# A change to a kernel

A Trainium2 kernel in raw Bass. Each change is traced through the code before it is run; then its result is given, and at the end why.

## The inputs

From the reference program:

~~~python
D_MODEL = 2048
BATCH = 1
SEQ = 256
DEPTH = 1
CHUNK = 64
N_MIXERS = 4
CONV_KERNEL = 31
LN_EPS = 1e-5
RWKV_HEAD_DIM = 64
RWKV_HEADS = D_MODEL // RWKV_HEAD_DIM
DECAY_LORA = 96
AAA_LORA = 96
GATE_LORA = 256
GN_EPS = 64e-5
SHORT_KERNEL = 3
FOX_HEAD_DIM = 128
FOX_HEADS = D_MODEL // FOX_HEAD_DIM
Q_BLOCK = 128
D_FF = 4 * D_MODEL
RMS_EPS = 1e-6
D_MIX = D_MODEL
D_POOL = D_MIX // 2
POOL_WINDOWS = (2, 4, 8, 16)
N_POOL_GROUPS = len(POOL_WINDOWS)
POOL_GROUP = D_POOL // N_POOL_GROUPS
D_ATTN = D_MIX - D_POOL
N_HEADS = 8
HEAD_DIM = D_ATTN // N_HEADS
IDX_HEADS = 16
IDX_DIM = 64
INDEXER_SCALE = (IDX_HEADS * IDX_DIM) ** -0.5
MAX_TOPK = 256
N_BUCKETS = 32
MAX_DISTANCE = 128
PEER_HEADS = 8
PEER_KEYS = 128
N_EXPERTS = PEER_KEYS * PEER_KEYS
PEER_QDIM = 256
PEER_HALF = PEER_QDIM // 2
PEER_TOPK = 16
PEER_CHUNK = 128
ALPHA = (2 * DEPTH) ** 0.25
BETA = (8 * DEPTH) ** -0.25
NEG_INF = -1e30
D_IN = sum(SPLIT_SIZES)
_drawn_inputs = setup_inputs
def setup_inputs(seed=0):
    out = dict(first_inputs(seed))
    for name, value in second_inputs(seed + 1).items():
        if name != "x":
            out[name + "_2"] = value
    return out
def setup_inputs(seed=0):
    import zlib
    import numpy as np
    out = dict(_drawn_inputs(seed))
    spreads = {}
    factors = {'norm1_g': 3.041,
     'cc_b_in': 3.117,
     'cc_ln_g': 2.944,
     'cc_ln_b': 3.298,
     'ln2_b_2': 2.79,
     'norm2_g': 3.358,
     'cc_dw_b': 3.354,
     'cc_b_out': 3.996}
    for name, (base, spread) in spreads.items():
        noise = np.random.default_rng([zlib.crc32(name.encode()), seed]).standard_normal(out[name].shape)
        drawn = base * np.exp(spread * noise) if base else spread * noise
        out[name] = __import__('jax').numpy.asarray(drawn.astype(out[name].dtype))
    for name, factor in factors.items():
        out[name] = (out[name] * factor).astype(out[name].dtype)
    return out
~~~

## The kernel

This version passes the check below. Parts that the changes do not touch are left out, as marked.

~~~python
from contextlib import ExitStack
import concourse.bass as bass
from concourse import mybir
F32 = mybir.dt.float32
F32R = mybir.dt.float32r
U32 = mybir.dt.uint32
ACT = mybir.ActivationFunctionType
ALU = mybir.AluOpType
AX = mybir.AxisListType.X
P = 128
TOK = 256
NT = TOK // P
D = 2048
KT = D // P
# ... lines 15 to 22 left out
HEADS = 8
# ... lines 24 to 43 left out
G_IN, G_OUT, G_MLP, G_PROJ, G_MIX, G_QRY, G_END = 0, 8, 12, 44, 54, 58, 62
# ... lines 45 to 58 left out
CHUNKS = ((0, 2), (2, 4), (4, 8), (8, 12), (12, 16))
C_ID, C_ONE, C_IOTA, C_CAUSAL, C_CNT, C_HOT, C_ALPHA, C_END = 0, 128, 256, 384, 896, 1920, 2304, 2432
V_N1, V_N2, V_FIN, V_BV, V_BG, V_DWB, V_LNG, V_LNB, V_BOUT, V_L1G, V_L1B, V_PSC, V_END = (
# ... lines 62 to 65 left out
def build(nc, a, out):
    with ExitStack() as ctx:
# ... lines 68 to 77 left out
        X = at("X", o_x, [P, KT, TOK])
# ... lines 79 to 83 left out
        raw = at("raw", o_raw, [P, 4, 4, 512])
# ... lines 85 to 88 left out
        VT = at("VT", o, [P, V_END]); o += V_END * 4
# ... lines 90 to 92 left out
        rstd = at("rstd", o, [P, TOK]); o += TOK * 4
# ... lines 94 to 124 left out
        score = at("score", o_z + 59 * KB + 256, [P, TOK])
# ... lines 126 to 136 left out
        qh = at("qh", o_z, [P, KT // 2, TOK])
# ... lines 138 to 219 left out
        bank = [psum(f"bank{m}") for m in range(4)]
        misc = [psum(f"misc{m}") for m in range(4)]
        x_banks = misc + bank[1:4] + bank[0:1]
        scratch = nc.dram_tensor("bias_rows", [HEADS * P * 384], F32).ap()
# ... lines 224 to 227 left out
        sub_used = sem("sub_used")
        bank_done = sems(*[f"bank_done{m}" for m in range(4)])
        bank_free = sems(*[f"bank_free{m}" for m in range(4)])
# ... lines 231 to 236 left out
        rbB_ok, brow_ps, brow_ok, brow_out = sems("rbB_ok", "brow_ps", "brow_ok", "brow_out")
        conv_step, dve_step, diag_ok, taps_ps = sems("conv_step", "dve_step", "diag_ok", "taps_ps")
        rsq_ok, hidh_ok, hid_ok = sems("rsq_ok", "hidh_ok", "hid_ok")
        NORMS = ("rms1", "lnc", "rms2", "rms3", "ln1")
        n_mean, n_meansb, n_cent, n_sq, n_var, n_eps, n_root, n_out, n_hi, n_op = (
            {n: sem(f"{n}_{what}") for n in NORMS if n[0] == "l" or what in ("out", "hi", "op")
             or n != "rms1" and what in ("mean", "sq", "eps", "root")}
# ... lines 244 to 246 left out
        wt_in, wt2_ok, poolw_in, BT_in, tail_ps, tail_ok = sems("wt_in", "wt2_ok", "poolw_in", "BT_in", "tail_ps", "tail_ok")
        pooled_ok, pool_ps, pm_ok, pm_hi, mix_op = sems("pooled_ok", "pool_ps", "pm_ok", "pm_hi", "mix_op")
        idx_ps, idx_rel, idx_acc = sems("idx_ps", "idx_rel", "idx_acc")
        v_ps, v_ok, lg_ps, lg_ok, cen_ok, exp_ok, prob_ok = sems(
            "v_ps", "v_ok", "lg_ps", "lg_ok", "cen_ok", "exp_ok", "prob_ok")
        pT_ps, pT_ok, att_ps, att_hi, att_lo = sems("pT_ps", "pT_ok", "att_ps", "att_hi", "att_lo")
        subk_in, subT_ps, subT_ok, hn_ps, hn_ok = sems("subk_in", "subT_ps", "subT_ok", "hn_ps", "hn_ok")
        key_ps, key_ok, gcen_ok, gexp_ok, eid_ok = sems(
            "key_ps", "key_ok", "gcen_ok", "gexp_ok", "eid_ok")
        row_in = sems(*[f"row_in{j}" for j in range(RING)])
        row_used, ering_ok, gelu_ok, coef_ok = sems("row_used", "ering_ok", "gelu_ok", "coef_ok")
# ... lines 258 to 263 stand in the diff
            "vhi_ok", "vlo_ok", "ghi_ok", "glo_ok", "piece_used", "vring_ok")
        v_in = part_in + [subk_in]
        alpha_ps, rest_ok, mixed_ok = sems("alpha_ps", "rest_ok", "mixed_ok")
        gb_in, var_ok, rt_ok, y_ok, y_out = sems("gb_in", "var_ok", "rt_ok", "y_ok", "y_out")
        wq_t_in, wq_z_in = poolw_in, wt_in
        turned_ps, turned_ok, pe_dot_ps, pe_dot_ok = cst2_in, brow_out, rows_in, consts_in
        TURNED_PS, TURNED_OK, PE_DOT_PS, PE_DOT_OK = 16, 16, 32, 16 * 11
        rowT = at("rowT", o_t, [P, 2, D])
        turn_banks = (bank[0], bank[1], bank[3], misc[0])
        def pe_dot(n):
            return (bank[2], misc[1], misc[2], misc[3])[(n + 3) % 4][:, 0:P]
# ... lines 275 to 296 left out
        def _(sp):
            def conv_chunk(c, g):
                for half in range(2):
                    sp.dma_start(raw[:, c, :, 256 * half:256 * half + 256],
                                 w_conv[bass.ds(g, 1), :, 4 * c:4 * c + 4, half, :]
                                 .rearrange("o p k n -> (o p) k n")).then_inc(raw_in[c], 16)
            def chunk(c, view, g, G):
                sp.wait_ge(lo_done, G * SUBS + (2 * c + 2 - SUBS))
                sp.dma_start(raw[:, c, :, :], view[bass.ds(g, 1), :, 4 * c:4 * c + 4, :]
                             .rearrange("o p k n -> (o p) k n")).then_inc(raw_in[c], 16)
            sp.dma_start(cst[:, 0:C_CAUSAL], a["table"][:, 0:C_CAUSAL]).then_inc(BT_in, 16)
            for c in range(4):
                cols = slice(c * D // 4, (c + 1) * D // 4)
                sp.dma_start(xnat[:, :, cols], a["x"][0].rearrange("(t p) d -> p t d", p=P)[:, :, cols]
# ... lines 311 to 313 left out
            sp.dma_start(cst[:, C_CAUSAL:C_END], a["table"][:, C_CAUSAL:C_END]).then_inc(cst2_in, 16)
            with sp.Fori(1, G_OUT) as g:
                for c in range(4):
                    sp.wait_ge(lo_done, g * SUBS + (2 * c + 2 - SUBS))
                    conv_chunk(c, g)
            with sp.Fori(0, 4) as g:
                for c in range(4):
                    chunk(c, w_co, g, g + G_OUT)
            with sp.Fori(0, 4) as q:
                for part, view in enumerate((w_1, w_2)):
                    with sp.Fori(0, 4) as g:
# ... lines 325 to 327 left out
            for i, g in enumerate(PROJ_ORDER):
                for c in range(4):
                    chunk(c, w_pr, g, G_PROJ + i)
            with sp.Fori(0, 4) as g:
                for c in range(4):
                    chunk(c, w_mx, g, g + G_MIX)
            for c in range(4):
                chunk(c, w_qr, 0, G_QRY)
            sp.wait_ge(n_var["ln1"], 1)
            sp.dma_start(wq_spare[0][:], w_qr[1, :, 0:8, :]).then_inc(wq_t_in, 16)
            for i in range(1, 3):
                sp.dma_start(wq_spare[i][:], w_qr[1, :, 4 + 4 * i:8 + 4 * i, :]).then_inc(wq_z_in, 16)
            for c in range(4):
# ... lines 341 to 347 stand in the diff
            for i in range(1, 3):
                sp.dma_start(wq_spare[i][:], w_qr[3, :, 4 + 4 * i:8 + 4 * i, :]).then_inc(wq_z_in, 16)
            def value_rows(i, slot):
                sp.dma_start(v_raw[:, slot], w_v[i]
                             ).then_inc(v_in[slot], 16)
            def load_gains():
                sp.wait_ge(glo_ok, KEYS // 2)
                for i, name in enumerate(("ln2_g", "ln2_b")):
                    sp.dma_start(gb[i][:], a[name].broadcast_to([P, D])).then_inc(gb_in, 16)
            sp.wait_ge(row_used, RING + TOK // 2 + HALF + 3 * SHARE)
            value_rows(0, 0)
            sp.wait_ge(row_used, RING + NT * SLOTS)
            for i in range(1, V_SLOTS):
                value_rows(i, i)
            for i in range(V_SLOTS, KEYS):
                if i == KEYS - 8:
                    load_gains()
                sp.wait_ge(piece_used, PIECES * (i - V_SLOTS + 3))
                value_rows(i, i % V_SLOTS)
            for t in range(NT):
                for half in range(2):
                    cols = slice(half * D // 2, (half + 1) * D // 2)
                    sp.wait_ge(y_ok, 2 * t + half + 1)
                    sp.dma_start(out[0, t * P:(t + 1) * P, cols], y[:, t, cols]).then_inc(y_out, 16)
            sp.wait_ge(y_out, 2 * 16 * NT)
        @block.gpsimd
        def _(pool):
            def low_weights(first, end):
                with pool.Fori(first, end) as G:
                    for s in range(SUBS):
                        pool.wait_ge(hi_done, G * SUBS + (s + 1))
                        nc.gpsimd.tensor_tensor(w_lo[:, s % 4], raw[:, s // 2, 2 * (s % 2):2 * (s % 2) + 2, :],
                                                w_hi[:, s % 4].bitcast(F32), ALU.subtract).then_inc(lo_done, 1)
            def centred_and_summed():
                pool.wait_ge(n_meansb["lnc"], 1)
                for first, end in ((0, 4), (4, 8), (8, 12), (12, 14)):
# ... lines 384 to 420 left out
            for t in range(NT):
                pool.wait_ge(bank_done[3], G_END if t else G_QRY)
# ... lines 423 to 475 left out
        def _(pe):
            def group(hi, lo, G, ready, base, step, order, hooks, both=None):
                for s in range(SUBS):
# ... lines 479 to 482 left out
                    for m in range(4):
                        if s == 0:
                            pe.wait_ge(bank_free[m], G + 1)
# ... lines 486 to 498 left out
                        if s == SUBS - 1:
                            last.then_inc(bank_done[m], 1)
                    if s < SUBS - 1:
                        last.then_inc(sub_used, 1)
# ... lines 503 to 510 left out
            for m in range(4):
                pe.sem_inc(bank_free[m], 1)
# ... lines 513 to 517 left out
            def turn_taps():
                pe.wait_ge(rows_in, 32)
                pe.wait_ge(n_out["rms1"], KT)
# ... lines 521 to 529 left out
            pe.wait_ge(BT_in, 16)
# ... lines 531 to 557 left out
            groups(A_hi, A_lo, G_IN, 1, n_op["rms1"], order=swap,
                   hooks={3: bias_rows(0, 3), 4: bias_rows(3, 6), 5: bias_rows(6, HEADS), 6: turn_taps})
            pe.wait_ge(vt_ok, 2)
            def taps(g, n=PE_TAPS, shifted=False):
                pe.wait_ge(brow_ok, HEADS)
                pe.wait_ge(diag_ok, g * (2 * PE_TAPS) + 2 * n)
                for i in range(2):
                    pe.wait_ge(bank_free[2 + i], g + 2)
# ... lines 566 to 572 left out
            def first_tiles():
                pe.wait_ge(zsum_ok, 1)
                nc.tensor.matmul(misc[2][:, TOK:2 * TOK], ones, rstd[:], start=True, stop=True).then_inc(n_mean["lnc"], 1)
            with pe.Fori(1, 7) as g:
                group(A_hi, A_lo, g, n_op["rms1"], 0, 1, swap, {1: lambda: taps(g - 1)})
            group(A_hi, A_lo, 7, n_op["rms1"], 0, 1, swap, {1: lambda: taps(6), 2: first_tiles})
# ... lines 579 to 582 left out
            for m in range(2):
                pe.wait_ge(bank_free[m], 9)
# ... lines 585 to 622 left out
            def tail_columns():
                pe.wait_ge(wt_in, 64)
                pe.wait_ge(n_out["rms3"], 2 * KT)
# ... lines 626 to 687 left out
            def second_logits():
                pe.wait_ge(lg_ok, HEADS)
# ... lines 690 to 692 left out
            def probs_of_block_1():
                pe.wait_ge(v_ok, 2)
                pe.wait_ge(lg_ok, 2 * HEADS)
# ... lines 696 to 714 left out
            def first_sum():
                pe.wait_ge(sum_ok, SHIFT_TILES)
                nc.tensor.matmul(misc[0][:, 0:TOK], ones, mix_sum[:], start=True, stop=True).then_inc(n_mean["ln1"], 1)
            groups(A_hi, A_lo, G_MIX, 3, mix_op, both=A)
            groups(A_hi, A_lo, G_MIX + 3, 1, mix_op, hooks={2: first_sum}, both=A)
            def rest_sum(m):
                pe.wait_ge(bank_free[m], G_QRY + 1)
                return nc.tensor.matmul(misc[2][:, 0:TOK], ones, X[:, SHIFT_TILES + m, :], start=(m == 0), stop=(m == 3))
            def rest_squares(m):
                pe.wait_ge(n_sq["ln1"], 3 + m + 1)
# ... lines 725 to 729 left out
            for m in range(1, 4):
                last = rest_sum(m)
                if m == 3:
                    last.then_inc(n_mean["ln1"], 1)
                rest_squares(m - 1)
            rest_squares(3).then_inc(n_var["ln1"], 1)
# ... lines 736 to 740 left out
            def tokens_turned(first):
                for r in range(first, first + 4):
                    if r >= 4:
                        pe.wait_ge(key_ok, SCORED.index((r % 2, 2 + (r - 4) // 2)) + 1)
                    for i in range(4):
                        t, k = r // 4, 4 * (r % 4) + i
                        last = nc.tensor.transpose(misc[r % 4][:, i * P:(i + 1) * P], X[:, k, t * P:(t + 1) * P], ident)
                    last.then_inc(hn_ps, 1)
            def score(dst, t, first, n):
                for i in range(first, first + n):
# ... lines 751 to 763 stand in the diff
            def key_scores(g):
                def work():
                    pe.wait_ge(bank_free[3], G_QRY + g + 2)
                    pe.wait_ge(hn_ok, 4)
                    if g != 2:
                        pe.wait_ge(key_ok, SCORED.index((1, g - 2) if g == 3 else (1, 0, 1)) + 1)
# ... lines 770 to 788 stand in the diff
                        hooks[s]()
                    if g % 2 == 0:
                        pe.wait_ge(raw_in[s // 2], (G_QRY + 10) * 16)
                    elif s == 0:
                        pe.wait_ge(wq_t_in, 16 + 16 * (g // 2 + 1))
                    elif s == 4:
                        pe.wait_ge(wq_z_in, 64 + 32 * (g // 2 + 1))
                    for m in range(4):
                        if s == 0:
                            pe.wait_ge(bank_free[m], G_QRY + g + 1)
                        for k in range(2):
                            kt = 2 * s + k
                            last = nc.tensor.matmul(bank[m][:, 0:TOK],
                                                    query_weight(g, kt)[:, m * P:(m + 1) * P],
# ... lines 803 to 815 stand in the diff
                queries(g, {2: key_scores(g - 1)})
            key_scores(3)()
            tokens_turned(4)
            pe.sem_inc(quad_ps, 2)
            pe.sem_inc(piece_used, 2 * PIECES)
            def turn_keys(t):
                pe.wait_ge(eid_ok, CHOSEN.index((t, 3)) + 1)
# ... lines 823 to 825 left out
            acc = ((bank[0], bank[1], misc[0]), (bank[2], bank[3], misc[1]))
# ... lines 827 to 835 left out
            def part_tokens(q):
                for c in range(4):
                    pe.wait_ge(hn_ok, 9 + max(4 * q + c - 1, 0))
                    nc.tensor.matmul((bank[2], misc[1])[c % 2][:], pick[:, q, :], hnat[:, 1, 512 * c:512 * c + 512],
                                     start=True, stop=True).then_inc(hn_ps, 1)
            def to_parts(src, at_col, n):
                pe.wait_ge(half_ok, n)
                for q in range(PARTS):
                    last = nc.tensor.matmul(bank[3][:, at_col + q * HALF:at_col + (q + 1) * HALF], pick[:, q, :], src,
# ... lines 845 to 884 left out
            for m in range(4):
                pe.wait_ge(bank_free[m], G_END + 1)
# ... lines 887 to 942 left out
        def _(act):
            def round_sub(G, s, raw_count):
                act.wait_ge(raw_in[s // 2], raw_count)
                if s >= 4:
                    act.wait_ge(sub_used, G * 7 + (s - 3))
                elif s == 3:
                    if not (isinstance(G, int) and G == 0):
                        act.wait_ge(bank_done[3], G)
                elif not (isinstance(G, int) and G == 0):
                    act.wait_ge(sub_used, G * 7 + (s - 2))
                nc.scalar.copy(w_hi[:, s % 4], raw[:, s // 2, 2 * (s % 2):2 * (s % 2) + 2, :]).then_inc(hi_done, 1)
# ... lines 954 to 963 left out
            def squares(n, src, first, end):
                nc.scalar.activation(T[:, first:end, :], src[:, first:end, :], ACT.Square).then_inc(n_sq[n], 1)
# ... lines 966 to 972 left out
            def take_root(n):
                act.wait_ge(n_eps[n], 1)
                nc.scalar.activation(root[:], rstd[:], ACT.Sqrt).then_inc(n_root[n], 1)
            def rms_tiles(n, g, base):
                for m in range(4):
                    k = 4 * g + m
                    act.wait_ge(n_out[n], k + 1)
                    nc.scalar.copy(A_hi[:, k, :], T[:, k, :]).then_inc(n_hi[n], 1)
                    if base + k >= 4:
                        act.wait_ge(ssq_ok, base + k - 3)
                    nc.scalar.activation(xsq[:, m, :], X[:, k, :], ACT.Square).then_inc(n_sq[n], 1)
# ... lines 984 to 1002 left out
            for r in range(8):
                if r == 3:
                    act.wait_ge(vt_ps, 1)
                    nc.scalar.copy(VT[:], bank[0][:, 0:V_END]).then_inc(vt_ok, 1)
# ... lines 1007 to 1015 left out
            def tap_diagonals(g, taps):
                for i in range(2):
                    for j in taps:
                        nc.scalar.activation(diag[:, i, j, :], ident, ACT.Copy,
                                             scale=dwT[:, bass.ds(2 * g + i, 1), j:j + 1].rearrange("p o j -> p (o j)")
                                             ).then_inc(diag_ok, 1)
            def sigmoids(g):
                for i in range(2):
# ... lines 1024 to 1026 left out
                    nc.scalar.activation(sig[:, i, :], bank[i][:, 0:TOK], ACT.Sigmoid,
                                         bias=VT[:, bass.ds(V_BG + i + 2 * g, 1)]).then_inc(bank_free[i], 1)
# ... lines 1029 to 1038 left out
            def bias_rows_out(first, end):
                for h in range(first, end):
                    act.wait_ge(brow_ps, h + 1)
                    nc.scalar.copy(brow[:, h, :], misc[h % 3][:, 0:384]).then_inc(brow_ok, 1)
# ... lines 1043 to 1051 left out
            act.wait_ge(brow_ok, HEADS)
# ... lines 1053 to 1078 left out
            for c, (first, end) in enumerate(CHUNKS):
                act.wait_ge(n_out["lnc"], c + 1)
                for k in range(first, end):
                    nc.scalar.activation(T[:, k, :], Z[:, k, :], ACT.Silu, bias=VT[:, V_LNB + k:V_LNB + k + 1],
                                         scale=VT[:, V_LNG + k:V_LNG + k + 1]).then_inc(silu_ok, 1)
                act.wait_ge(silu_ok, end)
                nc.scalar.copy(B_hi[:, first:end, :], T[:, first:end, :]).then_inc(n_hi["lnc"], 1)
# ... lines 1086 to 1096 left out
            def fold_banks(G):
                for m in range(4):
                    act.wait_ge(bank_done[m], G + 1)
                    act.sem_inc(passed, 1)
                    nc.scalar.copy(fold[:, m, :], bank[m][:, TOK:2 * TOK]).then_inc(fold_ok, 1)
            def mlp_in(q):
                for g in range(4):
# ... lines 1104 to 1106 left out
                    for m in range(4):
                        act.wait_ge(bank_free[m], G + 2)
# ... lines 1109 to 1131 left out
            def small_weights():
                take_root("rms3")
                act.wait_ge(n_op["rms3"], KT)
# ... lines 1135 to 1139 left out
            def mixer_tables():
                act.dma_start(poolw[:], a["pool_w"][0].rearrange("g (c p) n -> p g c n", p=P)).then_inc(poolw_in, 16)
                for h in range(HEADS):
                    first = h * P * 384 + P - 1
                    act.dma_start(BT[:, h, :], scratch[first:first + P * 383].rearrange("(p x) -> p x", x=383)[:, 0:TOK]
                                  ).then_inc(BT_in, 16)
# ... lines 1146 to 1148 left out
            def tail():
                act.wait_ge(tail_ps, 1)
                nc.scalar.copy(kw[:], misc[0][0:IDX_DIM + IDX_HEADS, 0:TOK]).then_inc(tail_ok, 1)
                round_sub(G_PROJ + 2, 3, landed(G_PROJ + 2))
                act.wait_ge(tail_ps, 2)
                act.wait_ge(n_op["rms3"], KT)
                nc.scalar.copy(kidx[:], misc[2][:, 0:TOK]).then_inc(tail_ok, 1)
# ... lines 1156 to 1161 left out
            def pool_scaled():
                for g in range(4):
                    act.wait_ge(pool_ps, g + 1)
                    for o in range(2):
                        nc.scalar.mul(proj[:, 2 * g + o, :], misc[g][:, o * TOK:(o + 1) * TOK],
                                      VT[:, V_PSC + 2 * g + o:V_PSC + 2 * g + o + 1]).then_inc(pm_ok, 1)
# ... lines 1168 to 1170 left out
            def values(i):
                for kb in range(NT):
                    act.wait_ge(v_ps, 2 * i + kb + 1)
                    nc.scalar.copy(vnat[:, kb, 512 * i:512 * i + 512], misc[2 + kb][:]).then_inc(v_ok, 1)
# ... lines 1175 to 1191 left out
            act.wait_ge(bank_done[3], G_MIX)
            for p in range(2):
                act.wait_ge(pm_ok, 4 * p + 4)
                nc.scalar.copy(A_hi[:, 4 * p:4 * p + 4, :], proj[:, 4 * p:4 * p + 4, :]).then_inc(pm_hi, 1)
            values(1)
            for n, (b, i) in enumerate(((1, 0), (0, 0), (1, 1), (0, 1))):
                act.wait_ge(att_ps, n + 1)
                nc.scalar.copy(A_hi[:, 8 + 4 * i:12 + 4 * i, b * P:(b + 1) * P],
                               misc[n][:].rearrange("p (i q) -> p i q", i=4)).then_inc(att_hi, 1)
            load_table(ACT.Sqrt, 3)
            with act.Fori(G_MIX, G_QRY - 1) as G:
                ahead(G, landed(G), landed(G + 1))
            act.dma_start(subk[:], a["peer_subkeys"][0].rearrange("i k d -> k i d")).then_inc(subk_in, 16)
            for s in range(3, SUBS):
                round_sub(G_QRY - 1, s, landed(G_QRY - 1))
                if s == 4:
                    first_mean("ln1", misc[0][:, 0:TOK], misc[0][:, TOK:2 * TOK])
                if s > 4:
                    act.wait_ge(n_cent["ln1"], s - 4)
                    squares("ln1", X, 4 * (s - 5), 4 * (s - 4))
            for m in range(4):
                act.wait_ge(bank_free[m], G_QRY + 1)
                squares("ln1", X, SHIFT_TILES + m, SHIFT_TILES + m + 1)
            rest_of_mean("ln1", misc[2][:, 0:TOK], shift)
            take_root("ln1")
            def query_out(g, m):
                act.wait_ge(bank_done[m], G_QRY + g + 1)
                nc.scalar.copy(qh[:, 4 * (g % 2) + m, :], bank[m][:, 0:TOK]).then_inc(bank_free[m], 1)
# ... lines 1220 to 1229 stand in the diff
                    scores(misc[2 * (g % 2) + t], t, 4 * g, 4)
            def tokens_out(first):
# ... lines 1232 to 1246 stand in the diff
                for m in range(4):
                    query_out(g, m)
            group_scores(3)
            tokens_out(4)
            def hot_quad(t, r, h):
                q, first = 2 * r + (h + 32 * t), 8 * r + 4 * h
                act.wait_ge(quad_ps, q + 1)
                act.sem_inc(passed, 1)
                for k in range(2):
                    for i in range(4):
                        nc.scalar.activation(hot[:, h, k, i, :], cst[:, C_IOTA:C_IOTA + KEYS], ACT.Abs,
                                             bias=neg_key[:, k, bass.ds(first + i, 1)]).then_inc(oh_ok, 1)
                act.wait_ge(oh_ok, 13 * q + 8)
                act.sem_inc(passed, 1)
                nc.scalar.activation(hot[:, h], hot[:, h], ACT.Relu, bias=cst[:, C_IOTA + 1:C_IOTA + 2], scale=-2.0
# ... lines 1262 to 1264 left out
                for i in range(4):
                    nc.scalar.activation(hot[:, h, 0, i, :], hot[:, h, 0, i, :], ACT.Copy,
                                         scale=coefT[:, t, bass.ds(first + i, 1)]).then_inc(oh_ok, 1)
            def weights_out(t, q, r, h):
                act.wait_ge(quad_ps, 2 * r + (h + 8 * q + 32 * t + 3))
                act.sem_inc(passed, 1)
                nc.scalar.copy(wmat[:, t * PARTS + q, :, bass.ds(8 * r + 4 * h, 4)].rearrange("p i n -> p n i"),
# ... lines 1272 to 1280 left out
            def weigh(t, first, end):
                act.wait_ge(row_used, RING + SLOTS * t + end)
                nc.scalar.activation(gelu[:, t, first:end], dots[:, t, first:end], ACT.Gelu).then_inc(gelu_ok, 1)
            def part_gelu(q):
                weigh(1, HALF + q * SHARE, HALF + (q + 1) * SHARE)
            def part_coefT(q):
                act.wait_ge(coefT_ps, 2 + q)
                nc.scalar.copy(coefT[:, 1, q * PART:(q + 1) * PART], misc[2][:, 0:PART]).then_inc(coefT_ok, 1)
            def part_tokens_out(q):
                for c in range(4):
                    act.wait_ge(hn_ps, 8 + 4 * q + c + 1)
                    nc.scalar.copy(hpart[q % 2][:, 512 * c:512 * c + 512], (bank[2], misc[1])[c % 2][:]).then_inc(hn_ok, 1)
            def keys_out(t):
                act.wait_ge(keyT_ps, t + 1)
                nc.scalar.mul(neg_key[:], misc[t][:, 0:2 * P].rearrange("p (s n) -> p s n", s=2), -1.0).then_inc(key_neg_ok, 1)
                if t:
                    nc.scalar.copy(keyT[:], misc[t][:, 0:2 * P].rearrange("p (s n) -> p s n", s=2)).then_inc(keyT_ok, 1)
# ... lines 1298 to 1301 left out
            def value_high(i, cols):
# ... lines 1303 to 1305 left out
                nc.scalar.copy(v_hi[i % 2][:, cols], v_raw[:, i % V_SLOTS, cols]).then_inc(vhi_ok, 1)
            def weights_high(i):
                act.wait_ge(piece_used, PIECES * i + 3)
                nc.scalar.copy(g_hi[:, i % 2].rearrange("p t (q n) -> p (t q) n", q=PARTS), wmat[:, :, i, :]).then_inc(ghi_ok, 1)
            def row_turned_out(n):
                if n >= 2:
                    act.wait_ge(pe_dot_ps, PE_DOT_PS + n - 1)
                for c in range(4):
                    act.wait_ge(turned_ps, TURNED_PS + 4 * n + c + 1)
                    nc.scalar.copy(rowT[:, n % 2, 512 * c:512 * c + 512], turn_banks[c][:]).then_inc(turned_ok, 1)
# ... lines 1316 to 1329 left out
            nc.scalar.copy(coefT[:, 0, :], misc[2][:, 0:P]).then_inc(coefT_ok, 1)
# ... lines 1331 to 1372 left out
            nc.scalar.copy(coef[:, 1, :], misc[3][:, 0:P]).then_inc(coefT_ok, 1)
# ... lines 1374 to 1382 left out
        def _(dve):
            step = Steps(dve, dve_step)
            V = nc.vector
            def over_tiles(tile, n):
                return tile.unsqueeze(1).broadcast_to([P, n, tile.shape[1]])
            def normalise(n, src, sums, pair, scaled, low):
                def less_rest(c):
                    first, end = CHUNKS[c]
                    tiles = src[:, first:end, :]
# ... lines 1392 to 1408 left out
            def reciprocal_root(n, ps, eps, done):
                dve.wait_ge(done, 1)
                V.tensor_scalar(rstd[:], ps[:, 0:TOK], eps, None, ALU.add).then_inc(n_eps[n], 1)
                dve.wait_ge(n_root[n], 1)
                step(V.reciprocal(rstd[:], root[:]))
            def low_part(n, c, src, hi, lo):
                first, end = CHUNKS[c]
                dve.wait_ge(n_hi[n], c + 1)
                V.tensor_tensor(lo[:, first:end, :], src[:, first:end, :], hi[:, first:end, :].bitcast(F32), ALU.subtract
                                ).then_inc(n_op[n], (end - first) // 2)
            def rms_tiles(n, g, gain, base):
                for m in range(4):
                    k = 4 * g + m
                    V.tensor_scalar(T[:, k, :], X[:, k, :], VT[:, gain + k:gain + k + 1], None, ALU.mult
                                    ).then_inc(n_out[n], 1)
# ... lines 1424 to 1511 left out
            def conv_scaled(c):
                first, end = CHUNKS[c]
# ... lines 1514 to 1517 left out
            for g in range(4):
# ... lines 1519 to 1524 left out
                for m in range(4):
                    dve.wait_ge(bank_free[m], G_OUT + g + 2)
                rms_tiles("rms2", g, V_N2, 0)
            def folded(q, G, g, late):
                for m in range(4):
                    dve.wait_ge(fold_ok, q * 32 + (16 * late + 4 * g + m + 1))
                    V.tensor_tensor(sq[:, m, :], bank[m][:, 0:TOK], fold[:, m, :], ALU.add).then_inc(bank_free[m], 1)
            def mlp_in(q):
                for g in range(4):
                    G = q * 8 + (G_MLP + g)
                    folded(q, G, g, 0)
                    for m in range(4):
                        dve.wait_ge(relu_ok, q * 16 + (4 * g + m + 1))
                        V.tensor_tensor(sq[:, m, :], relu[:, m, :], relu[:, m, :], ALU.mult).then_inc(rsq_ok, 1)
# ... lines 1539 to 1544 left out
            def mlp_out(q, last=False):
                for g in range(4):
                    G = q * 8 + (G_MLP + 4 + g)
                    folded(q, G, g, 1)
                    for m in range(4):
                        dve.wait_ge(bank_free[m], G + 2)
# ... lines 1551 to 1565 left out
            def read_out(i):
                G, first = G_PROJ + i, 4 * PROJ_ORDER[i]
                for m in range(4):
                    dve.wait_ge(bank_done[m], G + 1)
                    V.tensor_tensor(proj[:, first + m, :], bank[m][:, 0:TOK], rstd[:], ALU.mult
                                    ).then_inc(bank_free[m], 1)
                for m in range(4):
                    dve.wait_ge(bank_free[m], G + 2)
                dve.sem_inc(proj_ok, 4)
            def accumulate(b, heads, fill, before=0):
                nk = P * (b + 1)
                per = 512 // nk
                for i, h in enumerate(heads):
# ... lines 1579 to 1582 left out
                    V.scalar_tensor_tensor(score[:, 0:nk], misc[n % 4][:, (i % per) * nk:(i % per + 1) * nk],
                                           widx[:, b, h:h + 1], score[:, 0:nk] if before + i else causal(b),
                                           ALU.mult, ALU.add).then_inc(idx_acc, 1)
# ... lines 1586 to 1600 left out
            for k in range(KT):
                V.scalar_tensor_tensor(X[:, k, :], X[:, k, :], VT[:, V_FIN + k:V_FIN + k + 1], misc[3][:, 0:TOK],
                                       ALU.mult, ALU.mult).then_inc(n_out["rms3"], 1)
# ... lines 1604 to 1606 left out
            V.tensor_scalar(widx[:], misc[1][:, 0:TOK].rearrange("p (t n) -> p t n", t=NT)[:, :, IDX_DIM:IDX_DIM + IDX_HEADS],
                            IDX_SCALE, None, ALU.mult).then_inc(tail_ok, 1)
# ... lines 1609 to 1640 left out
            def softmax_in(b, fills):
                nk, l = P * (b + 1), L[b][:]
                per = 512 // nk
                for h in range(HEADS):
                    dve.wait_ge(lg_ps, fills + h // per + 1)
                    V.scalar_tensor_tensor(L[b][:, h, :], misc[h // per][:, (h % per) * nk:(h % per + 1) * nk],
                                           P ** -0.5, BT[:, h, TOK - nk:TOK], ALU.mult, ALU.add).then_inc(lg_ok, 1)
                dve.wait_ge(lg_ok, HEADS * (NT - b))
# ... lines 1649 to 1659 left out
            dve.wait_ge(BT_in, 16 * HEADS + 16)
# ... lines 1661 to 1680 left out
            for g in range(3):
                for m in range(4):
                    dve.wait_ge(bank_done[m], g + (G_MIX + 1))
                    xk = X[:, 4 * g + m, :]
                    step(V.scalar_tensor_tensor(xk, xk, ALPHA, bank[m][:, TOK:2 * TOK], ALU.mult, ALU.add))
                    V.tensor_tensor(xk, bank[m][:, 0:TOK], xk, ALU.add).then_inc(bank_free[m], 1)
                for m in range(4):
                    k = 4 * g + m
                    dve.wait_ge(bank_free[m], g + (G_MIX + 2))
                    if k:
                        dve.wait_ge(sum_ok, k)
                    V.tensor_tensor(mix_sum[:] if k == SHIFT_TILES - 1 else running, X[:, k, :], running, ALU.add
                                    ).then_inc(sum_ok, 1)
            dve.wait_ge(n_meansb["ln1"], 1)
            for p in range(3):
                V.tensor_tensor(X[:, 4 * p:4 * p + 4, :], X[:, 4 * p:4 * p + 4, :], over_tiles(minus_mean, 4), ALU.add
                                ).then_inc(n_cent["ln1"], 1)
            step(V.scalar_tensor_tensor(X[:, SHIFT_TILES:KT, :], X[:, SHIFT_TILES:KT, :], ALPHA, over_tiles(minus_mean, 4),
                                        ALU.mult, ALU.add))
            dve.wait_ge(sum_ok, SHIFT_TILES)
            pairs = misc[3][:].rearrange("p (k t) -> p k t", k=2)
            for k in range(0, SHIFT_TILES, 2):
                dve.wait_ge(n_sq["ln1"], k // 4 + 1)
# ... lines 1704 to 1707 left out
                    step(V.tensor_tensor(pairs, two, pairs, ALU.add))
                else:
                    V.tensor_tensor(T[:, 0:2, :], two, pairs, ALU.add).then_inc(sum_ok, 1)
            for m in range(4):
                xk = X[:, SHIFT_TILES + m, :]
                dve.wait_ge(bank_done[m], G_QRY)
                step(V.tensor_tensor(xk, bank[m][:, TOK:2 * TOK], xk, ALU.add))
# ... lines 1715 to 1724 stand in the diff
                    step(V.max(vals(i)[:, 0:8], src(i)), hold=i == n - 1)
                for i in range(n):
                    step(V.max_index(where(i)[:, 0:8], vals(i)[:, 0:8], src(i)), hold=False)
                    step(V.match_replace(wk(i), vals(i)[:, 0:8], src(i), TAKEN), hold=i == n - 1)
                for i in range(n):
                    step(V.max(vals(i)[:, 8:16], wk(i)), hold=i == n - 1)
                for i in range(n):
                    step(V.max_index(where(i)[:, 8:16], vals(i)[:, 8:16], wk(i)), hold=i == n - 1)
            def choose(t, g, *head):
# ... lines 1734 to 1753 left out
                for s in range(2):
                    oh = onehot[:, s, 0:16 * n].rearrange("p (h k) i -> p h k i", h=n)
                    step(V.tensor_tensor(oh, oh, pf[:, :, s, :].unsqueeze(2).broadcast_to(four), ALU.mult), hold=s)
                mine = slice(16 * first, 16 * (first + n))
                step(V.tensor_reduce(eijs[:, t, :, mine], onehot[:, :, 0:16 * n, :], AX, ALU.add))
                step(V.scalar_tensor_tensor(eidf[:, 0:16 * n], eijs[:, t, 0, mine], float(KEYS), eijs[:, t, 1, mine],
                                            ALU.mult, ALU.add))
# ... lines 1761 to 1794 left out
            def part_dots(q, first, n):
                dve.wait_ge(hn_ok, 9 + 4 * (q + 1))
                for i in range(q * SHARE + first, q * SHARE + first + n):
                    N = SLOTS + HALF + i
                    dve.wait_ge(row_in[i % RING], 16 * (N // RING) + 16)
                    V.tensor_tensor_reduce(out=part_row[PART_ROWS[i]], in0=part_row[PART_ROWS[i]], in1=hpart[q % 2][:],
                                           scale=1.0, scalar=0.0, op0=ALU.mult, op1=ALU.add,
                                           accum_out=dots[:, 1, HALF + i:HALF + i + 1]).then_inc(row_used, 1)
            def membership():
# ... lines 1804 to 1807 left out
                V.tensor_scalar(rest[:], hnat[:, :, DENSE:D], ALPHA, None, ALU.mult).then_inc(rest_ok, 1)
# ... lines 1809 to 1825 left out
            def one_hots(r):
                for h in range(2):
# ... lines 1828 to 1832 left out
                    for i in range(4):
                        V.tensor_scalar(hot[:, h, 0, i, :], iota,
                                        keyT[:, 0, bass.ds(8 * r + (4 * h + i), 1)],
                                        coefT[:, 1, bass.ds(8 * r + (4 * h + i), 1)],
                                        ALU.is_equal, ALU.mult).then_inc(oh_ok, 1)
            def coefficients(t, n):
                dve.wait_ge(gelu_ok, t + 1)
                V.tensor_tensor(coef[:, t, 0:n], gelu[:, t, 0:n], gate[:, t, 0:n], ALU.mult).then_inc(coef_ok, 1)
            def part_coefficients(q):
# ... lines 1842 to 1844 left out
                V.tensor_tensor(part_coef[:, HALF:SLOTS].rearrange("p (b s) -> p b s", b=PARTS), part_gate[:, q],
                                gelu[:, 1, mine].unsqueeze(1).broadcast_to([P, PARTS, SHARE]), ALU.mult).then_inc(coef_ok, 1)
# ... lines 1847 to 1855 left out
            def gathered(n):
# ... lines 1857 to 1859 left out
                V.scalar_tensor_tensor(rest[:, t, :], vrow[j], coef[:, t, n % SLOTS:n % SLOTS + 1],
                                       rest[:, t, :], ALU.mult, ALU.add).then_inc(row_used, 1)
# ... lines 1862 to 2002 left out
~~~

## The check

Each version is built for the chip and then run in the instruction-level simulator with its race detector on. The run must end, and the outputs must be finite and agree with the reference within bounds. A version can fail by a data race, a semaphore race, a deadlock, NaN or inf, wrong values, a read of memory that it has not written, or a refusal by the build. The simulator fills memory that was never written with NaN and refuses most reads of bytes that still belong to an earlier tile. The race detector takes semaphore waits and drains, with what follows from them, as order. Queue order serves between TensorE's matmuls and transposes, except in the row-tile case below; on another engine it does not order a compute instruction's write after an earlier compute instruction's read, whatever the distance. It also counts as data races, when nothing orders them, two engines on one PSUM bank and 32-partition quadrant, reads included; two matmuls from different row tiles of one tiling mode into one bank and quadrant; and two Pool instructions in which different Q7 cores both read or both write the same 16 partitions, the cores being counted from each operand's start partition. A wait on an engine's compute instruction covers its earlier compute instructions. Most reads of SBUF or PSUM bytes last written under another tensor's name are refused, padding included.

## Change 1, to the kernel above

~~~diff
--- before.py
+++ after.py
@@ -258,6 +258,8 @@
         keyT_ps, keyT_ok, coefT_ps, coefT_ok, oh_ok, quad_ps, mat_ok = sems(
             "keyT_ps", "keyT_ok", "coefT_ps", "coefT_ok", "oh_ok", "quad_ps", "mat_ok")
         key_neg_ok = sem("key_neg_ok")
+        fq_ps, fq_ok, ln1_scaled = rbB_ok, n_out["rms1"], BT_in
+        FQ_PS, FQ_OK, LN1_SCALED = 1, KT, 32
         zsum_ok = sem("zsum_ok")
         half_ok, half_ps = n_hi["ln1"], n_op["ln1"]
         vhi_ok, vlo_ok, ghi_ok, glo_ok, piece_used, vring_ok = sems(
@@ -341,7 +343,7 @@
                 if c < 3:
                     sp.wait_ge(sub_used, G_QRY * 7 + (2 * c + 2))
                 else:
-                    sp.wait_ge(bank_done[3], G_QRY + 1)
+                    sp.wait_ge(bank_done[1], G_QRY + 1)
                 sp.dma_start(raw[:, c, :, :], w_qr[2, :, 4 * c:4 * c + 4, :]).then_inc(raw_in[c], 16)
             sp.wait_ge(bank_done[3], G_QRY + 2)
             sp.dma_start(wq_spare[0][:], w_qr[3, :, 0:8, :]).then_inc(wq_t_in, 16)
@@ -751,13 +753,17 @@
                     last = nc.tensor.matmul(dst[:, (i - first) * P:(i - first + 1) * P], qh[:, i % 8, t * P:(t + 1) * P],
                                             subT[:, i % 2, :], start=True, stop=True)
                 last.then_inc(key_ps, 1)
-            def first_head():
+            def first_head(t):
+                if t == 0:
+                    pe.wait_ge(subT_ok, 1)
+                    pe.wait_ge(fq_ok, FQ_OK + 2)
+                else:
+                    pe.wait_ge(bank_free[2], G_QRY + 2)
+                    pe.wait_ge(bank_free[3], G_QRY + 2)
+                score(misc[t], t, 0, 2)
+            def second_head():
+                pe.wait_ge(bank_free[0], G_QRY + 2)
                 pe.wait_ge(bank_free[1], G_QRY + 2)
-                pe.wait_ge(subT_ok, 1)
-                for t in range(NT):
-                    score(misc[t], t, 0, 2)
-            def second_head():
-                pe.wait_ge(bank_free[3], G_QRY + 2)
                 pe.wait_ge(hn_ok, 4)
                 for t in range(NT):
                     score(misc[2 + t], t, 2, 2)
@@ -770,19 +776,28 @@
                     for t in range(NT):
                         score(misc[2 * (g % 2) + t], t, 4 * g, 4)
                 return work
-            def first_queries(*tiles):
-                for m in tiles:
-                    pe.wait_ge(bank_free[m], G_QRY + 1)
+            def head_0_queries(t):
+                banks = (bank[0], bank[1]) if t == 0 else (bank[2], bank[3])
+                for m in range(2):
+                    pe.wait_ge(bank_free[2 * t + m], G_QRY + 1)
                 for k in range(KT):
-                    pe.wait_ge(n_out["ln1"], 2 * (k // 2) + 2)
+                    if t and k == 4:
+                        first_head(0)
+                    pe.wait_ge(n_out["ln1"], k + 1)
                     pe.wait_ge(raw_in[k // 4], (G_QRY + 9) * 16)
-                    for m in tiles:
-                        last = nc.tensor.matmul(bank[m][:, 0:TOK], raw[:, k // 4, k % 4, m * P:(m + 1) * P], X[:, k, :],
-                                                start=(k == 0), stop=(k == KT - 1))
-                        if m == 3 and k % 2 and k < KT - 1:
-                            last.then_inc(sub_used, 1)
+                    for m in range(2):
+                        last = nc.tensor.matmul(banks[m][:, 0:P], raw[:, k // 4, k % 4, m * P:(m + 1) * P],
+                                                X[:, k, t * P:(t + 1) * P], start=(k == 0), stop=(k == KT - 1))
                         if k == KT - 1:
-                            last.then_inc(bank_done[m], 1)
+                            last.then_inc(bank_done[2 + m] if t else fq_ps, 1)
+            def head_1_queries(m):
+                pe.wait_ge(fq_ok, FQ_OK + m + 1)
+                for k in range(KT):
+                    last = nc.tensor.matmul(bank[m][:, 0:TOK], raw[:, k // 4, k % 4, (2 + m) * P:(3 + m) * P], X[:, k, :],
+                                            start=(k == 0), stop=(k == KT - 1))
+                    if m == 1 and k % 2 and k < KT - 1:
+                        last.then_inc(sub_used, 1)
+                last.then_inc(bank_done[m], 1)
             def queries(g, hooks):
                 for s in range(SUBS):
                     if s in hooks:
@@ -803,13 +818,14 @@
                                                     X[:, kt, :], start=(kt == 0), stop=(kt == KT - 1))
                         if s == SUBS - 1:
                             last.then_inc(bank_done[m], 1)
-            first_queries(0, 1)
             subkeys_turned()
-            first_head()
-            first_queries(2)
+            head_0_queries(0)
+            head_0_queries(1)
+            first_head(1)
+            head_1_queries(0)
             pe.wait_ge(key_ok, SCORED.index((1, 0, 0)) + 1)
             tokens_turned(0)
-            first_queries(3)
+            head_1_queries(1)
             second_head()
             queries(1, {})
             for g in range(2, 4):
@@ -1220,10 +1236,20 @@
             def scores(src, t, first, n):
                 nc.scalar.copy(s_sc[t][:, first:first + n, :], src[:, 0:n * P].rearrange("p (i k) -> p i k", i=n)
                                ).then_inc(key_ok, 1)
-            def head_scores(h):
-                for t in range(NT):
+            def head_scores(h, *tiles):
+                for t in tiles:
                     act.wait_ge(key_ps, SCORED.index((t, 0, h)) + 1)
                     scores(misc[2 * h + t], t, 2 * h, 2)
+            def head_0_out(t, m):
+                if t == 0:
+                    act.wait_ge(fq_ps, FQ_PS + m + 1)
+                else:
+                    act.wait_ge(bank_done[2 + m], G_QRY + 1)
+                nc.scalar.copy(qh[:, m, t * P:(t + 1) * P], bank[2 * t + m][:, 0:P]
+                               ).then_inc(bank_free[2 + m] if t else fq_ok, 1)
+            def head_1_out(m):
+                act.wait_ge(bank_done[m], G_QRY + 1)
+                nc.scalar.copy(qh[:, 2 + m, :], bank[m][:, 0:TOK]).then_inc(bank_free[m], 1)
             def group_scores(g):
                 for t in range(NT):
                     act.wait_ge(key_ps, SCORED.index((t, g)) + 1)
@@ -1232,15 +1258,23 @@
                 for r in range(first, first + 4):
                     act.wait_ge(hn_ps, r + 1)
                     nc.scalar.copy(hnat[:, r // 4, 512 * (r % 4):512 * (r % 4) + 512], misc[r % 4][:]).then_inc(hn_ok, 1)
-            query_out(0, 0)
-            query_out(0, 1)
+            for c, (first, end) in enumerate(CHUNKS):
+                act.wait_ge(ln1_scaled, LN1_SCALED + c + 1)
+                for k in range(first, end):
+                    nc.scalar.activation(X[:, k, :], X[:, k, :], ACT.Identity, bias=VT[:, V_L1B + k:V_L1B + k + 1],
+                                         scale=VT[:, V_L1G + k:V_L1G + k + 1]).then_inc(n_out["ln1"], 1)
             act.wait_ge(subT_ps, 1)
             nc.scalar.copy(subT[:], misc[3][:, 0:2 * P].rearrange("p (i k) -> p i k", i=2)).then_inc(subT_ok, 1)
-            head_scores(0)
-            query_out(0, 2)
+            for m in range(2):
+                head_0_out(0, m)
+            head_scores(0, 0)
+            for m in range(2):
+                head_0_out(1, m)
+            head_scores(0, 1)
+            head_1_out(0)
             tokens_out(0)
-            query_out(0, 3)
-            head_scores(1)
+            head_1_out(1)
+            head_scores(1, 0, 1)
             for g in range(1, 4):
                 if g > 1:
                     group_scores(g - 1)
@@ -1715,10 +1749,8 @@
                 V.tensor_tensor(xk, bank[m][:, 0:TOK], xk, ALU.add).then_inc(bank_free[m], 1)
             def mix_scaled(c):
                 first, end = CHUNKS[c]
-                step(V.tensor_tensor(X[:, first:end, :], X[:, first:end, :], over_tiles(rstd[:], end - first), ALU.mult))
-                for k in range(first, end):
-                    V.tensor_scalar(X[:, k, :], X[:, k, :], VT[:, V_L1G + k:V_L1G + k + 1],
-                                    VT[:, V_L1B + k:V_L1B + k + 1], ALU.mult, ALU.add).then_inc(n_out["ln1"], 1)
+                V.tensor_tensor(X[:, first:end, :], X[:, first:end, :], over_tiles(rstd[:], end - first), ALU.mult
+                                ).then_inc(ln1_scaled, 1)
             normalise("ln1", X, misc[1], shift, mix_scaled, lambda c: None)
             def top16(vals, where, src, wk, n):
                 for i in range(n):
~~~

### Trace

1. The diff, hunk by hunk.
 - Names: `fq_ps, fq_ok, ln1_scaled = rbB_ok, n_out["rms1"], BT_in`, with bases 1, KT = 16 and 32.
 - SP: the reload of `raw` chunk 3 waits on `bank_done[1]` instead of `bank_done[3]`.
 - PE: `first_head(t)` is split by token half (misc[0], misc[1]); `second_head` waits on bank_free[0] and [1].
 - PE: `first_queries` becomes `head_0_queries(t)` (banks 0,1 then 2,3, 128 columns) and `head_1_queries(m)` (banks 0,1, 256 columns).
 - PE: the order changes, with `subkeys_turned()` first.
 - ACT: new `head_scores(h, *tiles)`, `head_0_out`, `head_1_out`.
 - ACT: the gain and bias of ln1 on X move here, gated by `ln1_scaled`, and now make the `n_out["ln1"]` increments.
 - DVE: `mix_scaled` keeps only the multiply by rstd and increments `ln1_scaled`.

2. `fq_ok` base. `n_out["rms1"]` is awaited at KT by `turn_taps` as `pe.wait_ge(n_out["rms1"], KT)`, and there is one increment per tile, so 16 is its old final value. `head_0_out(0, m)` raises it to 17 and 18. `first_head(0)` waits for 18, and `head_1_queries(m)` waits for 17 and 18. The base agrees.

3. `fq_ps` base. The increments of `rbB_ok` are in left-out lines, so the base of 1 cannot be confirmed here. PE raises it after m = 0 and m = 1 at k = 15, and ACT waits for 2 and 3. That is consistent if the old total is 1.

4. SP reload of raw. In `head_1_queries(1)`, odd k from 1 to 13 raise `sub_used`, seven times, as the old m = 3 pass did. Chunk c waits for 2c+2, the value raised at k = 4c+3. Head 0's matmuls and `head_1_queries(0)` stand earlier on PE, whose MATMULs start and complete in program order. Chunk 3 waits for `bank_done[1] >= G_QRY + 1`, raised by the last k = 15 matmul. All readers of the chunk are covered.

5. PSUM hand-offs. Does `head_1_queries(0)` overwrite bank[0] while ACT reads it? ACT's read of bank[0] raises fq_ok to 17, which PE awaits; the same holds for bank[1] at 18. Banks 2 and 3 are filled by `head_0_queries(1)` and freed by `head_0_out(1, m)` to G_QRY+2, which `queries(1)` awaits. Banks 0 and 1 get one `bank_free` increment each from `head_1_out`, also G_QRY+2. Every bank gets one done and one free increment for this group, so later counts stay aligned.

6. Scores. `first_head(0)` writes misc[0] after qh tiles 0 and 1, columns 0:128, have been copied (fq_ok 18). `first_head(1)` follows bank_free[2] and [3], so columns 128:256 are written. `second_head` reads qh tiles 2 and 3 after bank_free[0] and [1]. key_ps still rises in the order (0,0,0), (1,0,0), then head 1. ACT awaits them in the same order.

7. `subkeys_turned` now comes before the query matmuls, and the result is read from misc[3], where DVE kept `pairs`. Previously the n_out waits stood in front of it. The DVE instruction that last reads `pairs` raises `sum_ok`, but the PE wait before the square sums is in left-out lines (725-729, 736-740). This remains undecided.

8. `ln1_scaled` base: what value has `BT_in` by then? Printed increments are:
 - SP: `sp.dma_start(cst[:, 0:C_CAUSAL], ...).then_inc(BT_in, 16)` gives 16, matching `pe.wait_ge(BT_in, 16)`.
 - ACT: `mixer_tables` runs `for h in range(HEADS)` with `.then_inc(BT_in, 16)`; h = 0 takes it to 32, h = 3 to 80, h = 7 to 144.
 DVE itself waits `dve.wait_ge(BT_in, 16 * HEADS + 16)`, which is 144, before the softmax. That part runs before the mix groups and ln1. No printed line lowers the semaphore. Its value on entry is therefore at least 144, not 32.

9. The ACT loop by hand. For c = 0, (0, 2), the wait is for 33; for c = 2, (4, 8), it is for 35; for c = 4, (12, 16), it is for 37. All five are at or below 144. DVE's own increments take the semaphore from 144 to 145 through 149, which no ACT wait demands. So none of the five waits holds ACT for the multiply.

10. Does another line order ACT behind DVE's scaling? Before the loop ACT runs `take_root("ln1")`: it waits for `n_eps`, computes root and raises `n_root`. DVE then does `dve.wait_ge(n_root[n], 1)`, `step(V.reciprocal(rstd[:], root[:]))`, and only afterwards the multiply in `mix_scaled`. The only order runs from ACT's root to DVE, not from DVE's multiply back to ACT. Between `take_root` and the new loop the printed code has only function definitions. ACT therefore goes straight to
 `nc.scalar.activation(X[:, k, :], X[:, k, :], ACT.Identity, ...)`
 while DVE reads and writes `X[:, first:end, :]` for the same tiles. X[:, 0, :] is read and written by both with nothing ordering them. That is a data race in SBUF.

11. Could this appear as a semaphore race first? The value 144 was awaited by DVE in the softmax part. The softmax results pass through PE to ACT's `att_ps` waits, all before ln1. The table increments are thus behind ACT's wait at 33, and that wait is met by increments already complete. The overlap on X is the direct finding. A deadlock does not follow: the waits pass too early rather than never.

12. The rest of the chain. PE waits `n_out["ln1"] >= k + 1`, raised by ACT in tile order, so PE is ordered behind ACT's activation but not behind DVE's late multiply. PE's matmul reads of X therefore race with DVE as well. The numbers would also be wrong: with ACT first, the bias is multiplied by rstd too.

13. Operand legality. The ACTIVATE takes SBUF input and output with `[P, 1]` scale and bias from VT, and the Trainium skill gives func(scale*in + bias) with per-partition pointers. The 128-column outputs stay within one bank. The build has nothing here to refuse.

14. Weighing. Step 7 is undecided and step 3 unconfirmed. Step 8 rests on printed counts and holds on every schedule: base 32 against an actual 144. The first consequence met is the unordered access to X by ACT and DVE right after the root. The forecast is a data race reported by the detector, ahead of any comparison of values.

Verdict before the run: it fails with a data race (chance of passing: 3 in 100).

### Result

The version failed with a data race.

~~~text
RaceCondition: Single-core race (core 0)
READ(X_49) without proper synchronization with prior op WRITE(X_49) which is DVE instruction #1309, but this READ is only synchronized with DVE instructions through #1308.
Prior Instruction I-18508 : DVE TensorTensor out=[dt.float32@X_49_set+512:[[4096, 128], [1, 512]]] in=[dt.float32@X_49_set+512:[[4096, 128], [1, 512]], dt.float32@shift_92_set:[[512, 128], [0, 2], [1, 256]]] op=AluOpType.add  update:S[dve_step]++1
Current Instruction I-13243 : ACT Activation wait:S[BT_in]>=34 out=[dt.float32@X_49_set+512:[[4096, 128], [1, 256]]] in=[dt.float32@X_49_set+512:[[4096, 128], [1, 256]], dt.float32@VT_56_set+162:[[184, 128], [1, 1]], dt.float32@VT_56_set+146:[[184, 128], [1, 1]], 0] func=ActivationFunctionType.Identity  update:S[ln1_out]++1
~~~

## Trying a fix

Steps 8 to 10 found it. BT_in already holds 16 + 16 * HEADS = 144, so ACT's `BT_in>=34`, chunk 1's wait from base 32, holds back nothing, and tile 2 is read unordered after DVE's `shift` add, #1309. The base must be 144.

~~~diff
--- before.py
+++ after.py
@@ -260,5 +260,5 @@
         key_neg_ok = sem("key_neg_ok")
         fq_ps, fq_ok, ln1_scaled = rbB_ok, n_out["rms1"], BT_in
-        FQ_PS, FQ_OK, LN1_SCALED = 1, KT, 32
+        FQ_PS, FQ_OK, LN1_SCALED = 1, KT, 16 * HEADS + 16
         zsum_ok = sem("zsum_ok")
         half_ok, half_ps = n_hi["ln1"], n_op["ln1"]
~~~

ACT now waits for 145 to 149, counts that only DVE's five chunk multiplies can supply after DVE's own wait for 144, so each activation follows the add and multiply of its chunk. PE follows through `n_out["ln1"]`, and no deadlock appears in the printed order. The remaining risks are the unconfirmed base 1 of `rbB_ok`, the early use of misc[3], and a left-out reuse of VT. They look smaller than the cured fault. Chance of passing: 83 in 100.

The patched version passed the check.

The pass confirms base 144 and, for this check, the base 1 of `rbB_ok`, the early use of misc[3] and the VT reads that the forecast left open; it shows nothing of why those hold, and the patched version was not run on a chip. The patch cures the fault: each ACT wait now needs DVE's increment for its own chunk. It gives up no part of the change. The printed code shows no other base to mend.

## Why change 1 failed

The rule that decides the case: a wait for at least a count does not wait for a later increment if increments that were complete earlier already meet it, and between engines the check takes as order only waits and drains, with what follows from them.

Before the change DVE applied rstd, gain and bias to X itself and raised `n_out["ln1"]` afterwards, so ACT wrote no scaled tile.

A chip would be harmed: the Trainium skill's architecture overview says engines run in parallel and synchronize only through semaphores, so ACT could read or overwrite X mid-normalisation.

The trace in hindsight. The forecast was right. Steps 8, 9 and 10 decided it and hold. Step 10 stressed the multiply on X[:, 0, :]; the reported pair is an earlier add on a later chunk. The missing order is the same.

Step 3 (base of `rbB_ok`) and step 7 (`pairs` in misc[3] before `subkeys_turned`) rested on left-out lines. The patched version keeps both and passes, so the check finds no fault there. PE's race with DVE and the wrong values named in step 12 were not reported for this version; both hang on the same base, which the patched version corrects.

To carry over. When a change reuses an old semaphore under a new name, add up every earlier increment, DMA ones by 16 and over all loop trips, and compare the total with the new base. A base that is too low can let new waits pass early.
